# A change to a kernel

A Trainium2 kernel in raw Bass. Each change is traced through the code before it is run; then its result is given, and at the end why.

## The inputs

From the reference program:

~~~python
D_MODEL = 1024
BATCH = 1
SEQ = 128
DEPTH = 2
DEC_BATCH = 1
DEC_SEQ = 128
PAST_LEN = 128
GRID_W = 64
ROPE_THETA = 10000.0
NORM_EPS = 1e-6
Q_BLOCK = 128
RET_HEADS = 4
RET_QK_DIM = 64
RET_V_DIM = 64
RET_CHUNK = 128
DIFF_HEADS = 4
DIFF_QK_DIM = 32
DIFF_V_DIM = 2 * DIFF_QK_DIM
MLA_HEADS = 8
MLA_Q_LORA = 256
MLA_KV_LORA = 128
MLA_NOPE_DIM = 64
MLA_ROPE_DIM = 32
MLA_V_DIM = 64
RET_QK_W = RET_HEADS * RET_QK_DIM
RET_V_W = RET_HEADS * RET_V_DIM
DIFF_QK_W = DIFF_HEADS * 2 * DIFF_QK_DIM
DIFF_V_W = DIFF_HEADS * DIFF_V_DIM
MLA_V_W = MLA_HEADS * MLA_V_DIM
MIX_W = RET_V_W + DIFF_V_W + MLA_V_W
IN_SPLITS = (RET_QK_W, RET_QK_W, RET_V_W, RET_V_W, DIFF_QK_W, DIFF_QK_W, DIFF_V_W, MLA_Q_LORA, MLA_KV_LORA, MLA_ROPE_DIM)
IN_W = sum(IN_SPLITS)
N_EXPERTS = 64
TOP_K = 6
N_GROUPS = 8
TOPK_GROUPS = 4
EXPERT_FF = 256
SHARED_FF = 256
ROUTED_SCALE = 2.5
EXPERT_BLOCK = 128
kernel_name = 'hybrid_ret_diff_mla_moe_dit_step'
~~~

The reference program's inputs, by name, type and shape:

~~~text
x_prompt: float32 [1, 128, 1024]
x_sample: float32 [1, 128, 1024]
cache_diff_k: float32 [1, 2, 4, 128, 64]
cache_diff_v: float32 [1, 2, 4, 128, 64]
cache_mla_ckv: float32 [1, 2, 128, 128]
cache_mla_kpe: float32 [1, 2, 128, 32]
state_ret_fwd: float32 [1, 2, 4, 64, 64]
state_ret_bwd: float32 [1, 2, 4, 64, 64]
c: float32 [1, 1024]
c_ctx: float32 [1024]
w_ada: float32 [2, 1024, 6144]
b_ada: float32 [2, 6144]
norm_mix: float32 [2, 1024]
norm_ffn: float32 [2, 1024]
norm_final: float32 [1024]
w_in: float32 [2, 1024, 2208]
ret_decay_fwd: float32 [2, 4]
ret_decay_bwd: float32 [2, 4]
diff_lambda: float32 [2, 4, 32]
diff_subln: float32 [2, 64]
mla_q_norm: float32 [2, 256]
mla_w_uq: float32 [2, 256, 768]
mla_kv_norm: float32 [2, 128]
mla_w_ukv: float32 [2, 128, 1024]
w_out: float32 [2, 1024, 1024]
router_w: float32 [2, 1024, 64]
router_bias: float32 [2, 64]
exp_w_gate: float32 [2, 64, 1024, 256]
exp_w_up: float32 [2, 64, 1024, 256]
exp_w_down: float32 [2, 64, 256, 1024]
sh_w_gate: float32 [2, 1024, 256]
sh_w_up: float32 [2, 1024, 256]
sh_w_down: float32 [2, 256, 1024]
~~~

## The kernel

This version passes the check below. Parts that the changes do not touch are left out, as marked.

~~~python
import math
from contextlib import ExitStack
import numpy as np
import concourse.bass as bass
from concourse import mybir
F32 = mybir.dt.float32
BF16 = mybir.dt.bfloat16
I32 = mybir.dt.int32
U32 = mybir.dt.uint32
ALU = mybir.AluOpType
ACT = mybir.ActivationFunctionType
AX = mybir.AxisListType
P = 128
D = 1024
NC_ = D // P
G = 2
T = G * P
DEPTH = 2
# ... lines 19 to 23 left out
MLA_H, MLA_N, MLA_R, MLA_V = 8, 64, 32, 64
# ... lines 25 to 27 left out
E = 64
GROUPS = 8
TOP_G, TOP_K = 4, 6
FF = 256
ROUTED_SCALE = 2.5
FIXED = 4
TURNS = 10
QUAD_CAP, PAIR_CAP = 32, 64
ROUNDS = 2 + 2 * TURNS
PER_TURN = 6
COLUMNS = E + PER_TURN
def quad_at(m):
    return FIXED + PER_TURN * m
def pair_at(m):
    return FIXED + PER_TURN * m + 4
# ... lines 43 to 49 stand in the diff
    a[:, 0] = np.eye(P)
    a[:, 1] = 1.0
# ... lines 52 to 70 left out
    a[:, 8] = np.maximum(i[None, :] - i[:, None], 0)
    a[:, 9] = np.maximum(i[:, None] - i[None, :], 0)
# ... lines 73 to 81 stand in the diff
        cap[quad_at(m):quad_at(m) + 4] = QUAD_CAP
        rank[pair_at(m):pair_at(m) + 2] = FIXED + 2 * m + np.arange(2)
        rank[quad_at(m):quad_at(m) + 4] = FIXED + 2 * TURNS + 4 * m + np.arange(4)
    a[:, 12, 16:16 + E] = cap
# ... lines 86 to 94 stand in the diff
        if l == 0:
            out += [("ada", n // 12, n % 12) for n in range(4)]
        if 2 * l in ADA_NORM:
            out.append(("ada", 1, ADA_NORM[2 * l] % 12))
        for k in range(5):
            out.append(("w_in", l, k))
# ... lines 101 to 108 left out
def trunk(nc, t, out):
    ctx = ExitStack()
    with ctx:
        def sb(name, shape, dt=F32):
            return ctx.enter_context(nc.sbuf_tensor(name, shape, dt))
        def sem(name):
            return ctx.enter_context(nc.semaphore(name))
        RING = 4
        gu = sb("gu", [P, RING, 2 * NC_ * FF])
        dn = sb("dn", [P, RING, 2, D])
# ... lines 119 to 124 left out
        b_ada = sb("b_ada", [P, DEPTH, 6, NC_])
        cond = sb("cond", [P, G, NC_])
        condw = sb("condw", [P, NC_, 32])
        mod = sb("mod", [P, DEPTH, 6, NC_, G])
        amp = sb("amp", [P, 2, NC_, G])
        rada = sb("rada", [P, 512])
# ... lines 131 to 151 left out
        def split(ap, *sizes):
            o, parts = 0, []
            for n in sizes:
                parts.append(ap[:, o:o + n])
                o += n
            return parts
# ... lines 158 to 192 left out
        xg = carve(NC_ * P).rearrange("p (c t) -> p c t", c=NC_)
# ... lines 194 to 222 left out
        fifth_gu = xh[:, :, :, :].rearrange("p a c t -> p (a c t)")
        fifth_dn = carve(2 * D).rearrange("p (j n) -> p j n", j=2)
        PS = ctx.enter_context(nc.psum_tensor("PS", [P, 8, 512], F32))
        def C(name, w=P, parts=P):
            return cst[0:parts, CO[name]:CO[name] + w]
        def col(name, w=1):
            o = CO["cols"] + COL[name]
            return cst[:, o:o + w]
# ... lines 231 to 243 left out
        def bc(ap, axis, n):
            u = ap.unsqueeze(axis)
            s = list(u.shape)
# ... lines 247 to 253 stand in the diff
            proj qk_ready rg_exp rv_ready dq_ready dk_ready cq_sq cqn_ready ckv_sq ckvn_ready
            decay_args decay_exps
# ... lines 256 to 262 left out
            zeroed sel_ready gated_ready gathered xg_a xg_b silu_ready hid_ready turned turn_out down_a parts_act parts_dve
            combined
# ... lines 265 to 273 stand in the diff
        starts = [0] + ends[:-1]
        item_slot, expert_slot = {}, []
        for l in range(DEPTH):
            off = 0 if l == 0 else expert_slot[l - 1][1]
# ... lines 278 to 305 stand in the diff
        def ada_here(step, l, k):
            for n in ADA_AT[l][k]:
                step(n)
        def projected(eng, l, k, part):
            if part == 0:
# ... lines 311 to 327 left out
        def chain(eng, own):
            count = [0]
            def link(ins):
                count[0] += 1
                ins.then_inc(own, 1)
                eng.wait_ge(own, count[0])
# ... lines 334 to 338 left out
        def over_flag(eng, l):
            eng.wait_ge(S["flag_ready"], l + 1)
# ... lines 341 to 346 stand in the diff
            o = ov[l]
            with sp.If(over_flag(sp, l) > 0):
                sp.wait_ge(S["up_done"], ROUNDS * (l + 1))
                sp.wait_ge(S["down_done"], ROUNDS * (l + 1))
                with sp.Fori(0, E) as e:
                    sp.wait_ge(o["comb"], e * OW + BEFORE)
                    x = expert_in(sp, l, bass.ds(e, 1))
                    for half, name in enumerate(("gate", "up")):
                        sp.dma_start(gu[:, 0, half * NC_ * FF:(half + 1) * NC_ * FF],
                                     t[f"exp_w_{name}"][l, bass.ds(x, 1)].rearrange("e (p c) n -> (e p) (c n)", c=NC_)
                                     ).then_inc(o["w"], 16)
                    sp.dma_start(dn[:, 0].rearrange("p j n -> p (j n)"),
                                 t["exp_w_down"][l, bass.ds(x, 1)].rearrange("e (p j) n -> (e p) (j n)", j=2)
                                 ).then_inc(o["w"], 16)
                sp.wait_ge(o["comb"], E * OW + BEFORE)
# ... lines 362 to 382 stand in the diff
                    sp.dma_start(dst, src).then_inc(S["small_in"], 16)
                    n_small[0] += 1
# ... lines 385 to 405 left out
            def load(dst, src, s):
                sp.dma_start(dst, src).then_inc(S[s], 16)
            for g, name in enumerate(("c_ctx", "c")):
                src = t[name] if name == "c_ctx" else t[name].rearrange("a d -> (a d)")
# ... lines 410 to 414 left out
            for l in range(DEPTH):
                for n in range(starts[l], ends[l]):
# ... lines 417 to 419 left out
                    if n - starts[l] >= RING:
                        sp.wait_ge(S["weights_used"], n - RING + 1)
                    elif l > 0:
                        sp.wait_ge(S["up_done"], ROUNDS * l - (1 if n - starts[l] < 3 else 0))
# ... lines 424 to 430 stand in the diff
                        src = t["w_in"][l].rearrange("(p c) n -> p c n", c=NC_)[:, :, 512 * it[2]:512 * it[2] + w]
                        dst = gu[:, slot, 0:NC_ * w].rearrange("p (c n) -> p c n", c=NC_)
                        sp.dma_start(dst, src).then_inc(gu_loaded[slot], 16)
                    elif it[0] == "w_out":
# ... lines 435 to 440 left out
                        src = t["w_out"][l, 512 * it[2]:512 * it[2] + 512].rearrange("(k p) n -> p k n", p=P)
                        dst = gu[:, slot, :].rearrange("p (k n) -> p k n", k=4)
                        sp.dma_start(dst, src).then_inc(gu_loaded[slot], 16)
                    elif it[0] == "mla":
                        sp.dma_start(gu[:, slot, 0:UQ].rearrange("p (k n) -> p k n", k=2),
                                     t["mla_w_uq"][l].rearrange("(k p) n -> p k n", p=P)).then_inc(gu_loaded[slot], 16)
                        sp.dma_start(gu[:, slot, UQ:UQ + UKV], t["mla_w_ukv"][l]).then_inc(gu_loaded[slot], 16)
                    else:
                        for half, name in enumerate(("gate", "up")):
                            sp.dma_start(gu[:, slot, half * NC_ * FF:(half + 1) * NC_ * FF],
                                         t[f"sh_w_{name}"][l].rearrange("(p c) n -> p (c n)", c=NC_)
                                         ).then_inc(gu_loaded[slot], 16)
                        if l > 0:
# ... lines 454 to 508 stand in the diff
            pool.memset(condw[:, :, :], 0.0)
            pool.memset(cr[:, :, :], 0.0).then_inc(S["zeroed"], 1)
            for name in ("hid_ready", "parts_dve"):
# ... lines 512 to 534 left out
        def _(act):
# ... lines 536 to 539 left out
            A(condw[:, :, 0:G], cond[:, :, :].rearrange("p g c -> p c g"), ACT.Silu).then_inc(S["cond_ready"], 1)
            settle("cond_ready")
            act.wait_ge(S["turned_x"], 1)
# ... lines 543 to 551 stand in the diff
                for b in range(4):
                    if k == 0:
# ... lines 554 to 558 left out
                A(small[:, 0:T], PS[:, 6, 0:T], ACT.Sqrt, bias=col("eps"), scale=1.0 / D).then_inc(S["std_ready"], 1)
# ... lines 560 to 566 left out
                for c in range(NC_):
                    act.wait_ge(S["xn_ready"], NC_ * k + c + 1)
                    A(hT[:, c, 0:P], xn[:, c, 0:P], ACT.Identity, scale=amp[:, w, c, 0:1],
                      bias=mod[:, l, 3 * w, c, 0:1]).then_inc(S["h_a"], 1)
# ... lines 571 to 581 left out
            for l in range(DEPTH):
# ... lines 583 to 699 left out
                for s in range(3):
                    for g in range(G):
                        if s == 0:
                            act.wait_ge(S["t_h"], 2 * l + g + 1)
                            src = PS[:, 2 * g:2 * g + 2, :].rearrange("p b (c t) -> p (b c) t", c=4)
                        else:
                            act.wait_ge(S["part_d"], 4 * l + 2 * (s - 1) + g + 1)
                            src = rem[:, g].rearrange("p (c t) -> p c t", c=NC_)
# ... lines 708 to 716 left out
                def gated_results(n):
                    half = slice(512 * n, 512 * n + 512)
                    A(yy[:, half], PS[:, 7 - n, :], ACT.Identity, scale=slot_gate[:, 0:1])
                    return A(ypart[0][:, half], PS[:, 7 - n, :], ACT.Identity, scale=slot_gate[:, 0:1])
                def second_part(n):
                    half = slice(512 * n, 512 * n + 512)
# ... lines 723 to 725 left out
                r0, g0 = ROUNDS * l, (ROUNDS + 1) * l
                act.wait_ge(S["gathered"], 2 * g0 + 1)
                A(xg[:, 0:4], PS[:, 4, :].rearrange("p (c t) -> p c t", c=4), ACT.Copy).then_inc(S["xg_a"], 1)
                def hidden_and_parts(m, u):
                    act.wait_ge(S["up_done"], m * 2 + (r0 + u + 1))
                    A(sact, PS[:, 5, 0:FF], ACT.Silu).then_inc(S["silu_ready"], 1)
                    act.wait_ge(S["gathered"], m * 4 + (2 * (g0 + u + 1) + 1))
                    A(xg[:, 0:4], PS[:, 4, :].rearrange("p (c t) -> p c t", c=4), ACT.Copy).then_inc(S["xg_a"], 1)
                    for n in range(2):
                        act.wait_ge(S["down_a" if n == 0 else "down_done"], m * 2 + (r0 + u + 1))
                        gated_results(n).then_inc(S["parts_act"], 1)
                    for n in range(2):
                        act.wait_ge(S["parts_dve"], m * 8 + (4 * (r0 + u) + n + 1 + BEFORE))
                        second_part(n).then_inc(S["parts_act"], 1)
                for u in range(2):
                    hidden_and_parts(0, u)
                with act.Fori(0, TURNS) as m:
                    for u in (2, 3):
                        hidden_and_parts(m, u)
                o = ov[l]
# ... lines 746 to 757 stand in the diff
                                second_part(n).then_inc(o["parts_act"], 1)
            for b in range(4):
                g, half = divmod(b, 2)
                act.wait_ge(S["turned_y"], b + 1)
                A(hT[:, 2 * b:2 * b + 2, :].rearrange("p c t -> p (c t)"), PS[:, 4 + b, :], ACT.Square,
                  accum_out=small[:, 2 * g + half:2 * g + half + 1]).then_inc(S["y_sq"], 1)
            act.wait_ge(S["y_ms"], 1)
            A(small[:, 6:8], small[:, 4:6], ACT.Sqrt, bias=col("eps"), scale=1.0 / D).then_inc(S["y_std"], 1)
# ... lines 766 to 771 left out
        def _(v):
# ... lines 773 to 775 left out
            v.tensor_copy(xT[:, :, P:T], PS[:, 2:4, :].rearrange("p b (c t) -> p (b c) t", c=4)).then_inc(S["xT_d"], 1)
# ... lines 777 to 797 stand in the diff
                    ALU.mult).then_inc(S["amp_ready"], 1)
                settle("amp_ready")
            def norm(k):
                v.wait_ge(S["std_ready"], k + 1)
# ... lines 802 to 805 left out
                def modulated(c):
                    v.wait_ge(S["xn_ready"], NC_ * k + c + 1)
                    ts(hT[:, c, P:T], xn[:, c, P:T], amp[:, w, c, 1:2], mod[:, l, 3 * w, c, 1:2], ALU.mult,
                       ALU.add).then_inc(S["h_d"], 1)
                if k == 0:
# ... lines 811 to 818 stand in the diff
                for c in range(NC_):
# ... lines 820 to 827 stand in the diff
                lam_r = r_lam(l).rearrange("p (a b d) -> p a b d", a=2, b=2)
                prod = small[:, 400:464].rearrange("p (a d) -> p a d", a=2)
                link(tt(prod, lam_r[:, :, 0], lam_r[:, :, 1], ALU.mult))
                v.tensor_reduce(small[:, 298:300], prod, AX.X, ALU.add).then_inc(S["decay_args"], 1)
# ... lines 832 to 836 left out
                for h in range(RET_H):
                    dst = dmat[:, h % 2, h // 2]
# ... lines 839 to 848 left out
            for l in range(DEPTH):
# ... lines 850 to 1046 left out
                for s in range(2):
                    for g in range(G):
                        v.wait_ge(S["part_a"], 6 * l + 2 * s + g + 1)
                        r = rem[:, g].rearrange("p (c t) -> p c t", c=NC_)
                        src = PS[:, 2 * g:2 * g + 2, :].rearrange("p b (c t) -> p (b c) t", c=4) if s == 0 else r
# ... lines 1052 to 1100 left out
                v.tensor_copy(order_i[0:1, l, :], PS[0:1, 4, 192:256]).then_inc(S["order_ready"], 1)
# ... lines 1102 to 1109 left out
                r0, g0, s0_ = ROUNDS * l, (ROUNDS + 1) * l, (ROUNDS + 2) * l
# ... lines 1111 to 1126 left out
                def remainder(n):
                    half = slice(512 * n, 512 * n + 512)
                    return tt(yy[:, half], yy[:, half], ypart[0][:, half], ALU.subtract)
                def third_part(n):
                    half = slice(512 * n, 512 * n + 512)
# ... lines 1132 to 1142 left out
                def hidden_and_parts(m, u, gate_next, choose_after):
                    b = u % 2
                    v.wait_ge(S["silu_ready"], m * 2 + (r0 + u + 1))
                    tt(hh, sact, PS[:, 5, FF:2 * FF], ALU.mult).then_inc(S["hid_ready"], 1)
                    v.wait_ge(S["turned"], m * 2 + (r0 + u + 1))
# ... lines 1148 to 1152 left out
                    v.tensor_copy(xg[:, 4:8], PS[:, 4, :].rearrange("p (c t) -> p c t", c=4)).then_inc(S["xg_b"], 1)
                    for n in range(2):
                        v.wait_ge(S["parts_act"], m * 8 + (4 * (r0 + u) + n + 1))
                        remainder(n).then_inc(S["parts_dve"], 1)
                    for n in range(2):
                        v.wait_ge(S["parts_act"], m * 8 + (4 * (r0 + u) + n + 3))
                        third_part(n).then_inc(S["parts_dve"], 1)
# ... lines 1160 to 1168 left out
                with v.If(over_flag(v, l) > 0):
                    with v.Fori(0, E) as e:
                        for w in range(OW):
                            v.wait_ge(o["comb"], e * OW + (w + BEFORE))
                            p_ap = pos.rearrange("p e g -> p (e g)")[:, bass.ds(e * 2, 2)]
                            w_ap = wgt.rearrange("p e g -> p (e g)")[:, bass.ds(e * 2, 2)]
                            cap = cst[:, bass.ds(e + (CO["cols"] + COL["cap"]), 1)]
                            ts(fl[:, 0:2], p_ap, cap, float(-P * w), ALU.subtract, ALU.add).then_inc(o["sel"], 1)
                            v.wait_ge(o["sel"], e * (3 * OW) + (3 * w + 1))
# ... lines 1178 to 1188 stand in the diff
                                remainder(n).then_inc(o["parts_dve"], 1)
                            for n in range(2):
                                v.wait_ge(o["parts_act"], e * (4 * OW) + (4 * w + n + 3))
                                third_part(n).then_inc(o["parts_dve"], 1)
# ... lines 1193 to 1202 left out
            tt(small[:, 4:6], small[:, 0:4:2], small[:, 1:4:2], ALU.add).then_inc(S["y_ms"], 1)
# ... lines 1204 to 1212 left out
        def _(pe):
            mmul = pe.matmul
            def turn(dst, src, parts=P):
# ... lines 1216 to 1223 left out
            def turn_caches():
# ... lines 1225 to 1230 left out
                for l in range(DEPTH):
                    turn(PS[:, 5, l * P:l * P + P], cl[:, l])
                for l in range(DEPTH):
                    ins = turn(PS[0:MLA_QK, 5, (2 + l) * P:(3 + l) * P], cr[:, l])
                ins.then_inc(S["turned_x"], 1)
            def piece(it):
# ... lines 1237 to 1267 stand in the diff
                        pe.wait_ge(S["sq_ready"], 4 * k + c // 2 + 1)
# ... lines 1269 to 1275 stand in the diff
                        pe.wait_ge(S["h_a"], NC_ * fresh + k + 1)
                        pe.wait_ge(S["h_d"], NC_ * fresh + k + 1)
                    ins = mmul(PS[0:lhs(k).shape[-1], bank, o:o + rhs(k).shape[-1]], lhs(k), rhs(k), start=(k == 0),
                               stop=(k == NC_ - 1))
                return ins
            for l in range(DEPTH):
                norm(2 * l)
                if l == 0:
                    pe.wait_ge(S["cond_ready"], 1)
                    pe.wait_ge(S["std_ready"], 1)
# ... lines 1286 to 1289 left out
                def wcol(w, a, n, width=512):
                    wv = w[:, 0:NC_ * width].rearrange("p (c n) -> p c n", c=NC_)
# ... lines 1292 to 1356 left out
                for g in range(G):
                    for m in range(2):
                        for b in range(2):
                            hp = slice(64 * b, 64 * b + 64)
# ... lines 1361 to 1364 left out
                for m in range(2):
                    for b in range(2):
                        hp = slice(64 * b, 64 * b + 64)
# ... lines 1368 to 1426 left out
                wv = w_ukv.rearrange("p (h n) -> p h n", h=MLA_H)[:, :, MLA_N:]
# ... lines 1428 to 1439 left out
                def scores(u):
# ... lines 1441 to 1445 left out
                    for c in range(2):
                        for r in range(4):
                            dst = PS[:, r, c * 256:c * 256 + nk * P]
# ... lines 1449 to 1525 left out
                pe.wait_ge(S["std_ready"], 2 * l + 2)
# ... lines 1527 to 1542 left out
                mmul(PS[0:2, 4, 192:256], cst[0:E, CO["cols"] + COL["i"]:CO["cols"] + COL["i"] + 2], chosen, start=True,
                     stop=True)
                pe.wait_ge(S["turned_masks"], l + 1)
# ... lines 1546 to 1552 stand in the diff
                def shared_down(quarter):
                    for c in (2 * quarter, 2 * quarter + 1):
                        for j in range(2):
                            ins = mmul(PS[:, c // 2, (c % 2) * T:(c % 2) * T + T], wd[:, j, c], shh[:, j],
# ... lines 1557 to 1559 left out
                pe.wait_ge(S["order_ready"], l + 1)
# ... lines 1561 to 1564 left out
                mmul(PS[:, 4, 2 * E:3 * E], C("ones"), mask[:, 1], start=False, stop=True).then_inc(S["rank_done"], 1)
                shared_down(1)
                r0, g0 = ROUNDS * l, (ROUNDS + 1) * l
                def gather(b, half):
                    for c in range(4 * half, 4 * half + 4):
                        for g in range(G):
                            for s in range(3):
                                ins = mmul(PS[:, 4, (c % 4) * P:(c % 4) * P + P], h3[:, g, s, c], onehot[b][:, g],
                                           start=(g == 0 and s == 0), stop=(g == 1 and s == 2))
                    return ins
                def scatter():
                    for c in range(NC_):
                        for y in ypart:
                            part = y.rearrange("p (t c) -> p c t", c=NC_)[:, c]
# ... lines 1579 to 1581 left out
                def turn_pair(b):
                    for j in range(2):
                        turn(PS[:, 6, j * P:j * P + P], hh.rearrange("p (t j) -> p j t", j=2)[:, j])
                    for g in range(G):
                        mmul(PS[:, 6, (2 + g) * P:(3 + g) * P], onehot[b][:, g], identb, start=True, stop=True)
                    for g in range(G):
                        ins = mmul(PS[:, 5, 0:2], gated[:, g], C("ones", 2), start=(g == 0), stop=(g == 1))
                    return ins
                pe.wait_ge(S["sel_ready"], (ROUNDS + 2) * l + 1)
                gather(0, 0).then_inc(S["gathered"], 1)
                shared_down(2)
# ... lines 1593 to 1612 stand in the diff
                    if u == 0:
                        pe.wait_ge(S["zeroed"], l + 2)
                    scatter()
                    pe.wait_ge(S["hid_ready"], m * 2 + (r0 + u + 1 + BEFORE))
                    pe.wait_ge(S["gated_ready"], m * 2 + (g0 + u + 1))
                    turn_pair(b).then_inc(S["turned"], 1)
# ... lines 1619 to 1647 stand in the diff
                pe.wait_ge(S["xg_b"], (ROUNDS + 1) * (l + 1))
                with pe.If(over_flag(pe, l) > 0):
                    with pe.Fori(0, E) as e:
# ... lines 1651 to 1675 stand in the diff
            for g in range(G):
                for c in range(NC_):
                    if g == 0 and c % 2 == 0:
                        pe.wait_ge(S["x_bank"], x_banks(2 * DEPTH - 1) + c // 2 + 1)
                    ins = turn(PS[:, 4 + 2 * g + c // 4, (c % 4) * P:(c % 4) * P + P], xT[:, c, g * P:g * P + P])
# ... lines 1681 to 1700 left out
~~~

## The check

Each version is built for the chip and then run in the instruction-level simulator with its race detector on. The run must end, and the outputs must be finite and agree with the reference within bounds. A version can fail by a data race, a semaphore race, a deadlock, NaN or inf, wrong values, a read of memory that it has not written, or a refusal by the build. The simulator fills memory that was never written with NaN and refuses most reads of bytes that still belong to an earlier tile.

## Change 1, to the kernel above

~~~diff
--- before.py
+++ after.py
@@ -43,7 +43,7 @@
 CONSTS = ["ident", "ones", "rot_d", "rot_m", "cos_d", "sin_d", "cos_m", "sin_m", "fwd", "bwd", "before", "iota", "cols",
           "order"]
 CO = {n: P * i for i, n in enumerate(CONSTS)}
-COL = {"i+1": 0, "C-i": 1, "C-1-i": 2, "i": 3, "eps": 4, "sel": 5, "first": 7, "cap": 16}
+COL = {"i+1": 0, "C-i": 1, "C-1-i": 2, "i": 3, "eps": 4, "sel": 5, "first": 13, "cap": 16}
 def shape_constants():
     a = np.zeros((P, len(CONSTS), P), np.float32)
     i = np.arange(P)
@@ -73,9 +73,11 @@
     a[:, 10] = i[:, None] < i[None, :]
     a[:, 11] = i[None, :]
     a[:, 12, 0], a[:, 12, 1], a[:, 12, 2], a[:, 12, 3], a[:, 12, 4] = i + 1, P - i, P - 1 - i, i, EPS
-    a[:, 12, 5], a[:, 12, 6] = i % 32 == 0, i % 32 == 1
+    for j in range(4):
+        for g in range(G):
+            a[32 * j + g, 12, 5 + (j // 2) * 4 + g * 2 + j % 2] = 1.0
     first = np.maximum(FIXED - i, 0) * 1e6 + (P - i)
-    a[:, 12, 7] = first
+    a[:, 12, 13] = first
     cap = np.full(E, PAIR_CAP)
     rank = np.arange(E)
     for m in range(TURNS):
@@ -86,9 +88,10 @@
     a[:, 13, 0:E], a[:, 13, E:2 * E] = first[:E], rank
     return a.reshape(P, len(CONSTS) * P)
 ADA_AT = [[[4], [5], [6], [7], [8], [9], [10, 11], [12], [13], [14, 15]],
-          [[], [], [], [], [18], [19], [20, 21], [22], [], [23]]]
-ADA_NORM = {1: 16, 2: 17}
-ADA_BY = [16, 24]
+          [[], [], [], [17], [18], [19], [20, 21], [22], [], [23]]]
+ADA_NORM = {2: 16}
+ADA_BY = [4, 6]
+THIRD = 2048
 def stream_items():
     out = []
     for l in range(DEPTH):
@@ -247,7 +250,8 @@
             s[axis] = n
             return u.to_broadcast(s)
         names = """const_in x_in mod_in small_in gain_in router_in router_done weights_used store_done
-            up_done down_done sh_down order_ready fifth_gu_in fifth_dn_in
+            gate_done up_done down_done sh_down order_ready sh_dn_in fixed_dn_in
+            quad_gate_in quad_up_in quad_dn_in pair_gate_in pair_up_in pair_dn_in
             cond_ready turned_x xT_a xT_d setup_evict_a setup_evict_d caches_placed
             ada_r ada_sel ada_mod
             sq_ready ss_ready std_ready xn_ready h_a h_d amp_ready
@@ -265,9 +269,8 @@
             turned_y y_sq y_ms y_std y_done act_own dve_own""".split()
         S = {n: sem(n) for n in names}
         gu_loaded = [sem(f"gu_loaded{j}") for j in range(RING)]
-        dn_loaded = [sem(f"dn_loaded{j}") for j in range(RING)]
         ov = [{n: sem(f"over{l}_{n}") for n in
-               "w sel gath xg up silu hid turn out down parts_act parts_dve comb".split()} for l in range(DEPTH)]
+               "w sel pe xg silu hid out parts_act parts_dve comb".split()} for l in range(DEPTH)]
         items = stream_items()
         number = {it: n for n, it in enumerate(items)}
         ends = [number[("shared", l, 0)] + 1 for l in range(DEPTH)]
@@ -278,28 +281,22 @@
             for n in range(starts[l], ends[l]):
                 item_slot[n] = (off + n - starts[l]) % RING
             expert_slot.append([(off + ends[l] - starts[l] + j) % RING for j in range(RING)])
-        loaded_at, cum, dcum = {}, [0] * RING, [0] * RING
-        gu_base, dn_base, shared_dn = [], [], []
+        loaded_at, cum, fixed_at = {}, [0] * RING, []
         for l in range(DEPTH):
             for n in range(starts[l], ends[l]):
                 cum[item_slot[n]] += 32 if items[n][0] in ("shared", "mla") else 16
                 loaded_at[items[n]] = cum[item_slot[n]]
-            dcum[RING - 1] += 16
-            shared_dn.append(dcum[RING - 1])
-            for j in range(RING):
+            for j in range(FIXED):
                 cum[expert_slot[l][j]] += 32
-                dcum[j] += 16
-            gu_base.append([cum[expert_slot[l][j]] for j in range(RING)])
-            dn_base.append(list(dcum))
-            for j in range(RING):
-                cum[expert_slot[l][j]] += 32 * TURNS * (2 if j == 0 else 1)
-                dcum[j] += 16 * TURNS * (2 if j == 0 else 1)
+            fixed_at.append([cum[expert_slot[l][j]] for j in range(FIXED)])
         UQ, UKV = 2 * MLA_H * MLA_QK, MLA_H * (MLA_N + MLA_V)
         def w_ada_view(it):
             _, l, q = it
-            return t["w_ada"][l].rearrange("(p c) n -> p c n", c=NC_)[:, :, q * 512:(q + 1) * 512]
+            third, quarter = divmod(q, 4)
+            return t["w_ada"][l].rearrange("(p c) n -> p c n", c=NC_)[:, 2 * quarter:2 * quarter + 2,
+                                                                      third * THIRD:(third + 1) * THIRD]
         items_ada = [("ada", n // 12, n % 12) for n in range(12 * DEPTH)]
-        ada_first = (0, 4, 16)
+        ada_flushed = (0, 4, 16)
         stores_in_layer = 6
         small_total = 16 * (4 + 4 * DEPTH + DEPTH * 7)
         mod_total = 16 * 3 * DEPTH
@@ -341,6 +338,7 @@
             return eng.value_load(flag_i[0:1, l:l + 1], min_val=0, max_val=1)
         BEFORE = 1
         OW = 2
+        GATHERED, UPPED, TURNED, DOWNED, PE_STEPS = 1, 3, 4, 5, 6
         def expert_in(sp, l, at):
             return sp.value_load(order_i[0:1, l, at], min_val=0, max_val=E - 1)
         def over_loads(sp, l):
@@ -362,21 +360,33 @@
         block = ctx.enter_context(nc.Block())
         @block.sync
         def _(sp):
-            def load_gu(j, l, x):
+            def gate_or_up(l, x, half):
+                return t[f"exp_w_{('gate', 'up')[half]}"][l, bass.ds(x, 1)].rearrange("e (p c) n -> (e p) (c n)", c=NC_)
+            def down(l, x):
+                return t["exp_w_down"][l, bass.ds(x, 1)].rearrange("e (p j) n -> (e p) (j n)", j=2)
+            def gu_block(j, l, half):
+                whole = gu[:, expert_slot[l][j], :] if j < RING else fifth_gu
+                return whole[:, half * NC_ * FF:(half + 1) * NC_ * FF]
+            def dn_block(j):
+                return (dn[:, j] if j < RING else fifth_dn).rearrange("p j n -> p (j n)")
+            def load_fixed(j, l):
                 slot = expert_slot[l][j]
-                for half, name in enumerate(("gate", "up")):
-                    src = t[f"exp_w_{name}"][l, bass.ds(x, 1)].rearrange("e (p c) n -> (e p) (c n)", c=NC_)
-                    dst = gu[:, slot, half * NC_ * FF:(half + 1) * NC_ * FF]
-                    sp.dma_start(dst, src).then_inc(gu_loaded[slot], 16)
-            def load_dn(j, l, x):
-                src = t["exp_w_down"][l, bass.ds(x, 1)].rearrange("e (p j) n -> (e p) (j n)", j=2)
-                sp.dma_start(dn[:, j].rearrange("p j n -> p (j n)"), src).then_inc(dn_loaded[j], 16)
-            def load_fifth_half(l, x, half):
-                src = t[f"exp_w_{('gate', 'up')[half]}"][l, bass.ds(x, 1)].rearrange("e (p c) n -> (e p) (c n)", c=NC_)
-                sp.dma_start(fifth_gu[:, half * NC_ * FF:(half + 1) * NC_ * FF], src).then_inc(S["fifth_gu_in"], 16)
-            def load_fifth_dn(l, x):
-                src = t["exp_w_down"][l, bass.ds(x, 1)].rearrange("e (p j) n -> (e p) (j n)", j=2)
-                sp.dma_start(fifth_dn.rearrange("p j n -> p (j n)"), src).then_inc(S["fifth_dn_in"], 16)
+                for half in range(2):
+                    sp.dma_start(gu_block(j, l, half), gate_or_up(l, j, half)).then_inc(gu_loaded[slot], 16)
+            def load_fixed_dn(j, l):
+                sp.dma_start(dn_block(j), down(l, j)).then_inc(S["fixed_dn_in" if j < RING - 1 else "sh_dn_in"], 16)
+            def load_quad(j, l, x, part):
+                if part == 2:
+                    sp.dma_start(dn_block(j), down(l, x)).then_inc(S["quad_dn_in"], 16)
+                else:
+                    sp.dma_start(gu_block(j, l, part), gate_or_up(l, x, part)
+                                 ).then_inc(S["quad_up_in" if part else "quad_gate_in"], 16)
+            def load_pair(j, l, x, part):
+                if part == 2:
+                    sp.dma_start(dn_block(j), down(l, x)).then_inc(S["pair_dn_in"], 16)
+                else:
+                    sp.dma_start(gu_block(j, l, part), gate_or_up(l, x, part)
+                                 ).then_inc(S["pair_up_in" if part else "pair_gate_in"], 16)
             def small_loads():
                 n_small = [0]
                 def load(dst, src):
@@ -424,7 +434,7 @@
                     slot = item_slot[n]
                     if it[0] == "ada":
                         src = w_ada_view(it)
-                        dst = gu[:, slot, :].rearrange("p (c n) -> p c n", c=NC_)
+                        dst = gu[:, slot, :].rearrange("p (c n) -> p c n", c=2)
                         sp.dma_start(dst, src).then_inc(gu_loaded[slot], 16)
                     elif it[0] == "w_in":
                         w = min(512, IN_W - 512 * it[2])
@@ -454,55 +464,46 @@
                             sp.wait_ge(S["down_done"], ROUNDS * l)
                         sp.dma_start(dn[:, RING - 1].rearrange("p j n -> p (j n)"),
                                      t["sh_w_down"][l].rearrange("(p j) n -> p (j n)", j=2)
-                                     ).then_inc(dn_loaded[RING - 1], 16)
+                                     ).then_inc(S["sh_dn_in"], 16)
                 for j in range(FIXED):
                     sp.wait_ge(S["weights_used"], ends[l] - RING + j + 1)
-                    load_gu(j, l, j)
+                    load_fixed(j, l)
                     if j == 1:
-                        load_dn(0, l, 0)
-                        load_dn(1, l, 1)
+                        load_fixed_dn(0, l)
+                        load_fixed_dn(1, l)
                     if j == 2:
-                        load_dn(2, l, 2)
-                r0 = ROUNDS * l
+                        load_fixed_dn(2, l)
+                r0, used = ROUNDS * l, [S[n] for n in ("gate_done", "up_done", "down_done")]
                 sp.wait_ge(S["order_ready"], l + 1)
-                x = expert_in(sp, l, slice(pair_at(0), pair_at(0) + 1))
-                load_fifth_half(l, x, 0)
-                load_fifth_half(l, x, 1)
-                load_fifth_dn(l, x)
+                xf = expert_in(sp, l, slice(pair_at(0), pair_at(0) + 1))
+                for part in range(3):
+                    load_pair(RING, l, xf, part)
                 sp.wait_ge(S["sh_down"], l + 1)
-                load_dn(3, l, 3)
-                for h in range(2):
-                    xs = [expert_in(sp, l, slice(quad_at(0) + j, quad_at(0) + j + 1)) for j in (2 * h, 2 * h + 1)]
-                    sp.wait_ge(S["up_done"], r0 + h + 1)
-                    for j in range(2):
-                        load_gu(2 * h + j, l, xs[j])
-                    sp.wait_ge(S["down_done"], r0 + h + 1)
-                    for j in range(2):
-                        load_dn(2 * h + j, l, xs[j])
+                load_fixed_dn(3, l)
+                xs = [expert_in(sp, l, slice(quad_at(0) + j, quad_at(0) + j + 1)) for j in range(4)]
+                xp = expert_in(sp, l, slice(pair_at(0) + 1, pair_at(0) + 2))
+                for part in range(3):
+                    for j in range(4):
+                        if j % 2 == 0:
+                            sp.wait_ge(used[part], r0 + j // 2 + 1)
+                        load_quad(j, l, xs[j], part)
+                for part in range(3):
+                    sp.wait_ge(used[part], r0 + 3)
+                    load_pair(0, l, xp, part)
                 with sp.Fori(0, TURNS - 1) as m:
-                    xp = expert_in(sp, l, bass.ds(m * PER_TURN + (pair_at(0) + 1), 1))
                     xs = [expert_in(sp, l, bass.ds(m * PER_TURN + (quad_at(1) + j), 1)) for j in range(4)]
                     xf = expert_in(sp, l, bass.ds(m * PER_TURN + pair_at(1), 1))
-                    sp.wait_ge(S["up_done"], m * 2 + (r0 + 3))
-                    load_gu(0, l, xp)
-                    for j in range(1, 4):
-                        load_gu(j, l, xs[j])
-                    sp.wait_ge(S["down_done"], m * 2 + (r0 + 3))
-                    load_dn(0, l, xp)
-                    for j in range(1, 4):
-                        load_dn(j, l, xs[j])
-                    sp.wait_ge(S["up_done"], m * 2 + (r0 + 4))
-                    load_gu(0, l, xs[0])
-                    for half in range(2):
-                        load_fifth_half(l, xf, half)
-                    sp.wait_ge(S["down_done"], m * 2 + (r0 + 4))
-                    load_dn(0, l, xs[0])
-                    load_fifth_dn(l, xf)
-                xp = expert_in(sp, l, slice(E - 1, E))
-                sp.wait_ge(S["up_done"], r0 + ROUNDS - 1)
-                load_gu(0, l, xp)
-                sp.wait_ge(S["down_done"], r0 + ROUNDS - 1)
-                load_dn(0, l, xp)
+                    xp = expert_in(sp, l, bass.ds(m * PER_TURN + (pair_at(1) + 1), 1))
+                    for part in range(3):
+                        sp.wait_ge(used[part], m * 2 + (r0 + 3))
+                        for j in range(1, 4):
+                            load_quad(j, l, xs[j], part)
+                        sp.wait_ge(used[part], m * 2 + (r0 + 4))
+                        load_quad(0, l, xs[0], part)
+                    for part in range(3):
+                        load_pair(RING, l, xf, part)
+                        sp.wait_ge(used[part], m * 2 + (r0 + 5))
+                        load_pair(0, l, xp, part)
                 over_loads(sp, l)
         @block.gpsimd
         def _(pool):
@@ -543,9 +544,11 @@
             A(xT[:, :, 0:P], PS[:, 0:2, :].rearrange("p b (c t) -> p (b c) t", c=4), ACT.Copy).then_inc(S["xT_a"], 1)
             settle("xT_a")
             def ada(n):
+                if n % 4 < 3:
+                    return
                 act.wait_ge(S["weights_used"], number[items_ada[n]] + 1)
-                if n >= 1:
-                    act.wait_ge(S["ada_sel"], n)
+                if n > 3:
+                    act.wait_ge(S["ada_sel"], n // 4)
                 A(rada[:, :], PS[:, 7, :], ACT.Copy).then_inc(S["ada_r"], 1)
                 settle("ada_r")
             def norm(k):
@@ -746,12 +749,12 @@
                 with act.If(over_flag(act, l) > 0):
                     with act.Fori(0, E) as e:
                         for w in range(OW):
-                            act.wait_ge(o["gath"], e * (2 * OW) + (2 * w + 1))
+                            act.wait_ge(o["pe"], e * (PE_STEPS * OW) + (PE_STEPS * w + GATHERED))
                             A(xg[:, 0:4], PS[:, 4, :].rearrange("p (c t) -> p c t", c=4), ACT.Copy).then_inc(o["xg"], 1)
-                            act.wait_ge(o["up"], e * OW + (w + 1))
+                            act.wait_ge(o["pe"], e * (PE_STEPS * OW) + (PE_STEPS * w + UPPED))
                             A(sact, PS[:, 5, 0:FF], ACT.Silu).then_inc(o["silu"], 1)
                             for n in range(2):
-                                act.wait_ge(o["down"], e * (2 * OW) + (2 * w + n + 1))
+                                act.wait_ge(o["pe"], e * (PE_STEPS * OW) + (PE_STEPS * w + DOWNED + n))
                                 gated_results(n).then_inc(o["parts_act"], 1)
                             for n in range(2):
                                 act.wait_ge(o["parts_dve"], e * (4 * OW) + (4 * w + n + 1 + BEFORE))
@@ -777,21 +780,19 @@
             settle("xT_d")
             v.wait_ge(S["xT_a"], 1)
             v.wait_ge(S["const_in"], 48)
-            def ada(n):
-                la, q = divmod(n, 12)
-                half = q % 2
-                hp = slice(64 * half, 64 * half + 64)
-                v.wait_ge(S["ada_sel"], n + 1)
-                tt(mod[hp, la, q // 2], PS[hp, 6, 0:16].rearrange("p (c g) -> p c g", g=G),
-                   bc(b_ada[hp, la, q // 2], 2, G), ALU.add).then_inc(S["ada_mod"], 1)
+            def ada(third):
+                la, q = divmod(third, 3)
+                v.wait_ge(S["ada_sel"], third + 1)
+                tt(mod[:, la, 2 * q:2 * q + 2], PS[:, 6, 0:32].rearrange("p (c s g) -> p s c g", s=2, g=G),
+                   bc(b_ada[:, la, 2 * q:2 * q + 2], 3, G), ALU.add).then_inc(S["ada_mod"], 1)
                 settle("ada_mod")
             def ada_lag(l, k):
                 for n in ADA_AT[l][k]:
-                    if n not in ada_first:
-                        ada(n - 1)
+                    if n % 4 == 0 and n not in ada_flushed:
+                        ada(n // 4 - 1)
             def amplify(k):
                 l, w = divmod(k, 2)
-                v.wait_ge(S["ada_mod"], (4, 16, 16, 24)[k])
+                v.wait_ge(S["ada_mod"], (1, 4, 4, 6)[k])
                 if k >= 2:
                     v.wait_ge(S["h_a"], NC_ * (k - 1))
                 stt(amp[:, w], mod[:, l, 3 * w + 1], 1.0, bc(gains[:, 2 * w + l], 2, G), ALU.add,
@@ -811,8 +812,7 @@
                     for c in range(NC_):
                         normed(c)
                     v.wait_ge(S["mod_in"], mod_total)
-                    for n in range(4):
-                        ada(n)
+                    ada(0)
                     amplify(0)
                 else:
                     normed(0)
@@ -820,8 +820,6 @@
                     if k > 0 and c + 1 < NC_:
                         normed(c + 1)
                     modulated(c)
-                if k in ADA_NORM and ADA_NORM[k] not in ada_first:
-                    ada(ADA_NORM[k] - 1)
             def lam_init_of(l):
                 return 0.8 - 0.6 * math.exp(-0.3 * l)
             def prepare(l):
@@ -1178,11 +1176,11 @@
                             tt(onehot[0], bc(C("iota"), 1, G), bc(fl[:, 0:2], 2, P), ALU.is_equal).then_inc(o["sel"], 1)
                             v.wait_ge(o["sel"], e * (3 * OW) + (3 * w + 2))
                             tt(gated, onehot[0], bc(w_ap, 2, P), ALU.mult).then_inc(o["sel"], 1)
-                            v.wait_ge(o["gath"], e * (2 * OW) + (2 * w + 2))
+                            v.wait_ge(o["pe"], e * (PE_STEPS * OW) + (PE_STEPS * w + GATHERED + 1))
                             v.tensor_copy(xg[:, 4:8], PS[:, 4, :].rearrange("p (c t) -> p c t", c=4)).then_inc(o["xg"], 1)
                             v.wait_ge(o["silu"], e * OW + (w + 1))
                             tt(hh, sact, PS[:, 5, FF:2 * FF], ALU.mult).then_inc(o["hid"], 1)
-                            v.wait_ge(o["turn"], e * OW + (w + 1))
+                            v.wait_ge(o["pe"], e * (PE_STEPS * OW) + (PE_STEPS * w + TURNED))
                             turned_out().then_inc(o["out"], 1)
                             for n in range(2):
                                 v.wait_ge(o["parts_act"], e * (4 * OW) + (4 * w + n + 1))
@@ -1237,31 +1235,31 @@
                 n = number[it]
                 pe.wait_ge(gu_loaded[item_slot[n]], loaded_at[it])
                 return gu[:, item_slot[n], :]
-            def ada_select(n):
-                half = (n % 12) % 2
-                pe.wait_ge(S["ada_r"], n + 1)
-                if n >= 1:
-                    pe.wait_ge(S["ada_mod"], n)
+            def ada_select(third):
+                pe.wait_ge(S["ada_r"], third + 1)
+                if third > 0:
+                    pe.wait_ge(S["ada_mod"], third)
                 for c in range(NC_):
-                    ins = mmul(PS[64 * half:64 * half + 64, 6, 2 * c:2 * c + 2],
-                               rada[:, :].rearrange("p (t c) -> p c t", c=NC_)[:, c], col("sel", 2), start=True, stop=True)
+                    for half in range(2):
+                        ins = mmul(PS[64 * half:64 * half + 64, 6, 4 * c:4 * c + 4],
+                                   rada[:, :].rearrange("p (t c) -> p c t", c=NC_)[:, c], col("sel", 8)[:, half:8:2],
+                                   start=True, stop=True)
                 ins.then_inc(S["ada_sel"], 1)
-            def ada(n, flush=False, norm=None):
+            def ada(n, flush=False):
                 w = piece(items_ada[n])
-                if n >= 1:
-                    pe.wait_ge(S["ada_r"], n)
-                wv = w.rearrange("p (c n) -> p c n", c=NC_)
-                for kk in range(2):
+                third, quarter = divmod(n, 4)
+                if quarter == 0 and third > 0:
+                    pe.wait_ge(S["ada_r"], third)
+                wv = w.rearrange("p (c n) -> p c n", c=2)
+                for c in range(2):
                     for j in range(4):
-                        k = 2 * j + kk
-                        ins = mmul(PS[32 * j:32 * j + 32, 7, :], condw[:, k, :], wv[:, k], start=(kk == 0), stop=(kk == 1))
+                        ins = mmul(PS[32 * j:32 * j + 32, 7, :], condw[:, 2 * quarter + c, :], wv[:, c, 512 * j:512 * j + 512],
+                                   start=(quarter == 0 and c == 0), stop=(quarter == 3 and c == 1))
                 ins.then_inc(S["weights_used"], 1)
-                if n not in ada_first:
-                    if norm is not None:
-                        pe.wait_ge(S["std_ready"], norm + 1)
-                    ada_select(n - 1)
+                if quarter == 0 and n not in ada_flushed:
+                    ada_select(third - 1)
                 if flush:
-                    ada_select(n)
+                    ada_select(third)
             def norm(k):
                 for c in range(NC_):
                     if c % 2 == 0:
@@ -1269,7 +1267,7 @@
                     ins = mmul(PS[:, 6, 0:T], C("ones"), hT[:, c], start=(c == 0), stop=(c == NC_ - 1))
                 ins.then_inc(S["ss_ready"], 1)
                 if k in ADA_NORM:
-                    ada(ADA_NORM[k], norm=k)
+                    ada(ADA_NORM[k])
             def project(bank, o, lhs, rhs, fresh=None):
                 for k in range(NC_):
                     if fresh is not None:
@@ -1546,7 +1544,7 @@
                 for a in range(4):
                     ins = mmul(PS[:, 4, 256 + E * a:256 + E * a + E], turned_in[:, a], chosen, start=True, stop=True)
                 ins.then_inc(S["sorted"], 1)
-                pe.wait_ge(dn_loaded[RING - 1], shared_dn[l])
+                pe.wait_ge(S["sh_dn_in"], 32 * l + 16)
                 pe.wait_ge(S["sh_h"], l + 1)
                 pe.wait_ge(S["part_a"], 6 * l + 6)
                 wd = dn[:, RING - 1].rearrange("p j (t c) -> p j c t", c=NC_)
@@ -1593,20 +1591,21 @@
                 shared_down(3).then_inc(S["sh_down"], 1)
                 pe.wait_ge(S["xg_a"], g0 + 1)
                 gather(0, 1).then_inc(S["gathered"], 1)
-                def ring_gu(j):
-                    return gu[:, expert_slot[l][j], :].rearrange("p (u k n) -> p k u n", u=2, k=NC_)
-                def expert_round(m, u, gus, dns):
+                def halves(whole):
+                    return whole.rearrange("p (u k n) -> p u k n", u=2, k=NC_)
+                def expert_round(m, u, gus, dns, gates_in, ups_in, downs_in):
                     b, w = u % 2, P // len(gus)
                     pe.wait_ge(S["xg_b"], m * 2 + (g0 + u + 1))
                     pe.wait_ge(S["xg_a"], m * 2 + (g0 + u + 1))
                     pe.wait_ge(S["hid_ready"], m * 2 + (r0 + u + BEFORE))
-                    for _, loaded, count in gus:
-                        pe.wait_ge(loaded, count)
-                    for k in range(NC_):
-                        for h, (weights, _, _) in enumerate(gus):
-                            ins = mmul(PS[w * h:w * h + w, 5, :], xg[:, k, w * h:w * h + w], weights[:, k],
-                                       start=(k == 0), stop=(k == NC_ - 1))
-                    ins.then_inc(S["up_done"], 1)
+                    for half, loads in enumerate((gates_in, ups_in)):
+                        for loaded, count in loads:
+                            pe.wait_ge(loaded, count)
+                        for k in range(NC_):
+                            for h, weights in enumerate(gus):
+                                ins = mmul(PS[w * h:w * h + w, 5, FF * half:FF * half + FF], xg[:, k, w * h:w * h + w],
+                                           weights[:, half, k], start=(k == 0), stop=(k == NC_ - 1))
+                        ins.then_inc(S["up_done" if half else "gate_done"], 1)
                     pe.wait_ge(S["sel_ready"], m * 2 + ((ROUNDS + 2) * l + u + 2))
                     gather(1 - b, 0).then_inc(S["gathered"], 1)
                     pe.wait_ge(S["parts_dve"], m * 8 + (4 * (r0 + u) + BEFORE))
@@ -1619,29 +1618,27 @@
                     pe.wait_ge(S["xg_a"], m * 2 + (g0 + u + 2))
                     gather(1 - b, 1).then_inc(S["gathered"], 1)
                     pe.wait_ge(S["turn_out"], m * 2 + (r0 + u + 1))
-                    for _, loaded, count in dns:
-                        pe.wait_ge(loaded, count)
+                    pe.wait_ge(*downs_in)
                     for n in range(2):
                         for j in range(2):
-                            for h, (weights, _, _) in enumerate(dns):
+                            for h, weights in enumerate(dns):
                                 ins = mmul(PS[w * h:w * h + w, 7 - n, :], hidT[:, j * P + w * h:j * P + w * h + w],
                                            weights[:, j, 512 * n:512 * n + 512], start=(j == 0), stop=(j == 1))
                         ins.then_inc(S["down_a" if n == 0 else "down_done"], 1)
-                gl, dl = [gu_loaded[s] for s in expert_slot[l]], dn_loaded
-                gb, db = gu_base[l], dn_base[l]
+                slots = [halves(gu[:, expert_slot[l][j], :]) for j in range(RING)] + [halves(fifth_gu)]
+                downs = [dn[:, j] for j in range(RING)] + [fifth_dn]
                 for u in range(2):
-                    expert_round(0, u, [(ring_gu(j), gl[j], gb[j]) for j in (2 * u, 2 * u + 1)],
-                                 [(dn[:, j], dl[j], db[j]) for j in (2 * u, 2 * u + 1)])
+                    js = (2 * u, 2 * u + 1)
+                    expert_round(0, u, [slots[j] for j in js], [downs[j] for j in js],
+                                 [(gu_loaded[expert_slot[l][j]], fixed_at[l][j]) for j in js], [],
+                                 (S["sh_dn_in"], 32 * l + 32) if u else (S["fixed_dn_in"], 48 * l + 48))
+                t0 = TURNS * l + 1
                 with pe.Fori(0, TURNS) as m:
-                    expert_round(m, 2, [(ring_gu(0), gl[0], m * 64 + (gb[0] + 32))] +
-                                 [(ring_gu(j), gl[j], m * 32 + (gb[j] + 32)) for j in range(1, 4)],
-                                 [(dn[:, 0], dl[0], m * 32 + (db[0] + 16))] +
-                                 [(dn[:, j], dl[j], m * 16 + (db[j] + 16)) for j in range(1, 4)])
-                    fifth = fifth_gu.rearrange("p (u k n) -> p k u n", u=2, k=NC_)
-                    expert_round(m, 3, [(fifth, S["fifth_gu_in"], m * 32 + 32 * (TURNS * l + 1)),
-                                        (ring_gu(0), gl[0], m * 64 + (gb[0] + 64))],
-                                 [(fifth_dn, S["fifth_dn_in"], m * 16 + 16 * (TURNS * l + 1)),
-                                  (dn[:, 0], dl[0], m * 32 + (db[0] + 32))])
+                    expert_round(m, 2, slots[0:4], downs[0:4], [(S["quad_gate_in"], m * 64 + 64 * t0)],
+                                 [(S["quad_up_in"], m * 64 + 64 * t0)], (S["quad_dn_in"], m * 64 + 64 * t0))
+                    expert_round(m, 3, [slots[4], slots[0]], [downs[4], downs[0]],
+                                 [(S["pair_gate_in"], m * 32 + 32 * t0)], [(S["pair_up_in"], m * 32 + 32 * t0)],
+                                 (S["pair_dn_in"], m * 32 + 32 * t0))
                 pe.wait_ge(S["parts_dve"], 4 * r0 + 4 * ROUNDS + BEFORE)
                 scatter()
                 o = ov[l]
@@ -1651,25 +1648,25 @@
                         for w in range(OW):
                             pe.wait_ge(o["sel"], e * (3 * OW) + (3 * w + 3))
                             pe.wait_ge(o["xg"], e * (2 * OW) + (2 * w + BEFORE))
-                            gather(0, 0).then_inc(o["gath"], 1)
+                            gather(0, 0).then_inc(o["pe"], 1)
                             pe.wait_ge(o["xg"], e * (2 * OW) + (2 * w + 1 + BEFORE))
-                            gather(0, 1).then_inc(o["gath"], 1)
+                            gather(0, 1).then_inc(o["pe"], 1)
                             pe.wait_ge(o["xg"], e * (2 * OW) + (2 * w + 2 + BEFORE))
                             pe.wait_ge(o["hid"], e * OW + (w + BEFORE))
                             pe.wait_ge(o["w"], e * 48 + 48)
                             guv = gu[:, 0, :].rearrange("p (u k n) -> p k u n", u=2, k=NC_)
                             for k in range(NC_):
                                 ins = mmul(PS[:, 5, :], xg[:, k], guv[:, k], start=(k == 0), stop=(k == NC_ - 1))
-                            ins.then_inc(o["up"], 1)
+                            ins.then_inc(o["pe"], 1)
                             pe.wait_ge(o["hid"], e * OW + (w + 1 + BEFORE))
                             pe.wait_ge(o["parts_dve"], e * (4 * OW) + (4 * w + BEFORE))
-                            turn_pair(0).then_inc(o["turn"], 1)
+                            turn_pair(0).then_inc(o["pe"], 1)
                             pe.wait_ge(o["out"], e * OW + (w + 1))
                             for n in range(2):
                                 for j in range(2):
                                     ins = mmul(PS[:, 7 - n, :], hidT[:, j * P:j * P + P],
                                                dn[:, 0, j, 512 * n:512 * n + 512], start=(j == 0), stop=(j == 1))
-                                ins.then_inc(o["down"], 1)
+                                ins.then_inc(o["pe"], 1)
                             pe.wait_ge(o["parts_dve"], e * (4 * OW) + (4 * w + 4 + BEFORE))
                             scatter().then_inc(o["comb"], 1)
                 mmul(PS[:, 6, 0:2], ident, col("sel", 2), start=True, stop=True).then_inc(S["combined"], 1)
~~~

### Trace

1. Hunks in order.
 - COL/constants: `first` moves to column 13; `sel` becomes eight columns, 5..12.
 - ADA tables: thirds of 2048 columns, four quarter items each; `ADA_BY = [4, 6]`.
 - Semaphores: `dn_loaded` and the fifth pair go; gate/up/down load semaphores and `gate_done` come in; overflow PE semaphores merge into `pe`.
 - Bookkeeping: `gu_base`, `dn_base`, `shared_dn` become `fixed_at`.
 - SP: loads split into gate, up and down parts in `gu`, `dn`, `fifth_gu`, `fifth_dn`.
 - ACT/DVE/PE ada: banks 7 and 6, `rada`, `mod`.
 - PE experts: `halves`, bank 5 in two column halves, new waits.
 - Overflow: waits on `o["pe"]`.

2. Constants. `sel` takes 5 + (j//2)*4 + g*2 + j%2, so 5..12. `eps` is at 4, `first` at 13, `cap` from 16. No overlap. The final `col("sel", 2)` is only a two-column operand on a marker matmul.

3. Ada arithmetic. `w_ada_view` yields [P, 2, 2048], and the slot's 4096 elements viewed with c=2 match. Quarter q uses `condw[:, 2 * quarter + c]`, rows p*8 + 2q + c, which matches. Chunk j lands on partitions 32j in bank 7. For j=3, g=1 the constant sits at offset 4+2+1 = 7. `col("sel", 8)[:, half:8:2]` with half=1 takes offsets 1, 3, 5, 7, so position 3 is s=1, g=1. Output columns 4c..4c+3 are (s, g), and DVE reads `"p (c s g) -> p s c g"` over 32 columns. `mod[:, la, 2q:2q+2]` is [P, 2, 8, G] and the bias broadcast on axis 3 has the same shape. Feature 512j + 8t + c goes to section j//2 and partition 64*(j%2)+t. Correct.

4. Does accumulation in bank 7 survive over four items? `start` is set only for quarter 0, c=0, once in each 32-partition quadrant, and the Trainium skill's PSUM page keeps has_written per bank and quadrant. A new third waits `ada_r >= third`. For n=4 that is 1, given by ACT after n=3. For n=8 it is 2, after n=7. Whether other code writes bank 7 between quarters lies in lines left out. DVE: n=8 calls `ada(1)`, n=12 calls `ada(2)`; n=4 and n=16 are in `ada_flushed`. `amplify` waits 1, 4, 4, 6, matching six thirds.

5. Fixed and shared down loads. `sh_dn_in` gains 16 from the shared load and 16 from fixed 3: waits 32l+16 and 32l+32. Fixed 3 is issued only after `sh_down >= l+1`, which PE raises after its first wait, so the second load cannot fill the first count. `fixed_dn_in` gains 48 per layer; round 0 waits for all 48, and round 1's `dn[:, 2]` is covered by that earlier wait on the same engine.

6. Quad counts. Layer 0: t0=1, turn 0 waits 64. The initial four gate loads wait `gate_done` 1, 1, 2, 2. Loop m=0 issues j=1..3 after `gate_done >= 3`, raised by turn 0 after its 64-wait, then j=0 after 4. Turn 1 waits 128. Middle turn 5 waits 384; last turn 9 waits 640 = 10*64. Layer 1 has t0=11, so 704. No later load can substitute for an unfinished earlier one.

7. Pair counts. First pair: RING parts after `order_ready`, slot 0 parts after count r0+3; wait 32. Loop m=0: RING parts follow `down_done >= 4`, slot 0 follows `used[part] >= 5`. Could SP's wait for 5 block the loads that round 5 needs? Round 5 is turn 1, u=2, and all quad parts were issued earlier in the same SP trip. No cycle. Last SP trip m=8 waits 21 for slot 0, round u=2 of turn 9, also reachable.

8. Overflow `pe`: two gathers (1, 2), up (3), turn (4), downs (5, 6); `PE_STEPS` is 6. ACT waits 1, 3, 5, 6 and DVE waits 2, 4. With w=1 offset 6, e stride 12. All increments come from PE in order. Consistent. Its `guv` view is `p k u n`, indexed `guv[:, k]`, shape [P, 2, 256], 512 columns, right.

9. The new view in the expert rounds:
 `return whole.rearrange("p (u k n) -> p k u n", u=2, k=NC_)`. For a 4096-element slot this is [P, 8, 2, 256]: axis 1 is k, axis 2 is u.
 The matmul takes `weights[:, half, k]`. Axis 1 receives half (0 or 1) and axis 2 receives k, which runs `for k in range(NC_)`, 0..7. Is there another transposition on the way? `slots = [halves(gu[:, expert_slot[l][j], :]) ...]` is passed straight as `gus`, and `for h, weights in enumerate(gus)` does not change it. No line reorders the axes.
 - half=0, k=0: offset 0, correct.
 - half=0, k=1: index 1 on u, offset 2048, the up block of row block 0. The gate block k=1 lies at offset 256. Wrong, and in the turns the up load need not be awaited yet.
 - half=0, k=2: index 2 on an axis of size 2. Out of range. As a raw offset it is 4096, the first element past the slot.
 - k=7: offset 14336; from ring slot 3 (start 12288) this is 26624, beyond the 16384 elements of `gu`.
 This is met while tracing round 0 of layer 0, before any turn.

10. Bank 5 halves: the second `start` clears only status bits after the gate group finished, so its data stand. With h sharing the bank, widths are 64 or 32 partitions, whole quadrants. This is sound and does not rescue step 9.

11. Weighing. The ada rewrite and the semaphore arithmetic hold in the printed lines. The axis mix-up in step 9 is certain on every schedule. An index of 2 on an axis of length 2 goes out of range at the first expert round. If indices were not checked, offsets would run into other slots and past the tensor, bringing races and wrong weights. The printed lines do not show which component raises the error, and a builder report is the nearest alternative. The forecast is failure by an out-of-bounds access at `weights[:, half, k]`.

Verdict before the run: it reads memory that it has not written, or goes out of bounds (chance of passing: 3 in 100).

### Result

The version passed the check. It also gave the right result on a Trainium2 chip.

## Why change 1 passed

A near version failed with a semaphore race:

~~~text
SemaphoreRace: PE (I-4435) waits for semaphore $115 fixed_dn_in >= 48, which can be met by SP (I-147) (incremented it to 16), SP (I-148) (incremented it to 32), SP (I-152) (incremented it to 48) and also by SP (I-148) (incremented it to 32), SP (I-152) (incremented it to 48), SP (I-174) (incremented it to 64): on hardware the wait may pass after either.
~~~

From that version to this one:

~~~diff
--- before.py
+++ after.py
@@ -375,5 +375,5 @@
                     sp.dma_start(gu_block(j, l, half), gate_or_up(l, j, half)).then_inc(gu_loaded[slot], 16)
             def load_fixed_dn(j, l):
-                sp.dma_start(dn_block(j), down(l, j)).then_inc(S["fixed_dn_in"], 16)
+                sp.dma_start(dn_block(j), down(l, j)).then_inc(S["fixed_dn_in" if j < RING - 1 else "sh_dn_in"], 16)
             def load_quad(j, l, x, part):
                 if part == 2:
@@ -1545,5 +1545,5 @@
                     ins = mmul(PS[:, 4, 256 + E * a:256 + E * a + E], turned_in[:, a], chosen, start=True, stop=True)
                 ins.then_inc(S["sorted"], 1)
-                pe.wait_ge(S["sh_dn_in"], 16 * (l + 1))
+                pe.wait_ge(S["sh_dn_in"], 32 * l + 16)
                 pe.wait_ge(S["sh_h"], l + 1)
                 pe.wait_ge(S["part_a"], 6 * l + 6)
@@ -1632,5 +1632,5 @@
                     expert_round(0, u, [slots[j] for j in js], [downs[j] for j in js],
                                  [(gu_loaded[expert_slot[l][j]], fixed_at[l][j]) for j in js], [],
-                                 (S["fixed_dn_in"], 16 * (FIXED * l + 3 + u)))
+                                 (S["sh_dn_in"], 32 * l + 32) if u else (S["fixed_dn_in"], 48 * l + 48))
                 t0 = TURNS * l + 1
                 with pe.Fori(0, TURNS) as m:
~~~

The easiest place to break was the count of the fixed experts' down loads. PE raises `sh_down` before its first down wait in round 0, and SP issues `load_fixed_dn(3, l)` after `sh_down`. Nothing therefore orders that fourth load after round 0's wait.

The near version put all four on `fixed_dn_in`. The message shows the result: `>= 48` can be met by I-147, I-148 and I-152, or by I-148, I-152 and I-174. I-174 is likely the load of fixed expert 3. With it, the wait could pass while `dn[:, 0]` is still arriving. The DMA page supports this: DMAs in flight together complete in no fixed order, and one semaphore shared by them does not say which has landed.

Here `S["fixed_dn_in" if j < RING - 1 else "sh_dn_in"]` moves the fourth load away. Round 0 waits for all three remaining loads, `48 * l + 48`. On `sh_dn_in`, PE passes `32 * l + 16` before raising `sh_down`, so the expert load cannot fill that count; round 1 then needs `32 * l + 32`. Round 1's `dn[:, 2]` is covered by the wait of 48.

The quad and pair counts hold likewise: a reload waits for a `used[part]` count that PE reaches only after its own load wait.

The trace in hindsight. Step 9 went wrong, and step 11 leaned on it; what step 10 says of the bank 5 halves stands on its own. It paired the view `"p (u k n) -> p k u n"` with the index `weights[:, half, k]` and called the failure certain on every schedule. A right result in the simulator and on the chip excludes that reading: gate block 1 must come from offset 256, not 2048, so the view and the index that ran must agree in axis order. The index `weights[:, half, k]` fits only the order `p u k n`, which is what `halves` must return; the order `p k u n` belongs to the removed `ring_gu` and to the overflow view `guv`. The quoted view should have been compared again with the diff, character by character, before a certain fault was declared.

Steps 5, 6 and 7 recount correctly. Step 5 named the ordering through `sh_down` that keeps the two loads on `sh_dn_in` apart. It did not say why expert 3 must stay off `fixed_dn_in`, which is the risk that the near version exposed. Step 6 asserted that no later load can substitute; the `used[part]` waits bear it out.

To carry over. When several DMA loads are merged onto one semaphore, list every load that SP may issue before PE passes each wait, and require that the count includes each of them that is not ordered after the loads the wait counts. Recheck both quoted lines before resting a certain failure on an axis order.
